# A change to a kernel

A Trainium2 kernel in Tile for eight cores. Each change is traced through the code before it is run; then its result is given, and at the end why.

## The inputs

From the reference program:

~~~python
D_MODEL = 1024
BATCH = 1
SEQ = 256
DEPTH = 2
N_MIXERS = 4
D_FF = 2816
N_MOD = 9
EPS = 1e-6
Q_BLOCK = 128
GRID_W = 64
POOL_WINDOWS = (2, 4, 8, 16)
N_POOL = len(POOL_WINDOWS)
POOL_GROUP = D_MODEL // N_POOL
DIFF_HEADS = 8
DIFF_HEAD_DIM = D_MODEL // DIFF_HEADS // 2
DIFF_V_DIM = 2 * DIFF_HEAD_DIM
ROPE_THETA = 500000.0
ROT_DIM = DIFF_HEAD_DIM // 4
GQA_HEADS = 8
GQA_KV_HEADS = 2
GQA_HEAD_DIM = D_MODEL // GQA_HEADS
GQA_GROUP = GQA_HEADS // GQA_KV_HEADS
GQA_Q_DIM = GQA_HEADS * GQA_HEAD_DIM
GQA_KV_DIM = GQA_KV_HEADS * GQA_HEAD_DIM
AXIAL_THETA = 10000.0
AXIAL_DIM = GQA_HEAD_DIM // 2
CONV_WIDTH = 3
kernel_name = "hybrid_interleaved_adaln_encoder"
_drawn_inputs = setup_float32
def setup_float32(seed: int = 0) -> dict:
    key = jax.random.key(0)
    ks = jax.random.split(key, 24)
    def nrm(k, shape, scale):
        return jax.random.normal(k, shape, jnp.float32) * scale
    D = D_MODEL
    return {
        "x": nrm(ks[0], (BATCH, SEQ, D), 1.0),
        "c": nrm(ks[1], (BATCH, D), 1.0),
        "mod_w": nrm(ks[2], (DEPTH, D, N_MOD * D), 0.5 * D ** -0.5),
        "mod_b": nrm(ks[3], (DEPTH, N_MOD * D), 0.02),
        "norm_g": 1.0 + nrm(ks[4], (DEPTH, 3, D), 0.1),
        "ffn_w_gu": nrm(ks[5], (DEPTH, 2, D, 2 * D_FF), D ** -0.5),
        "ffn_w_down": nrm(ks[6], (DEPTH, 2, D_FF, D), D_FF ** -0.5),
        "pool_w": nrm(ks[7], (N_POOL, POOL_GROUP, POOL_GROUP), POOL_GROUP ** -0.5),
        "pool_scale": 1.0 + nrm(ks[8], (D,), 0.1),
        "diff_w_qkv": nrm(ks[9], (D, 3 * D), D ** -0.5),
        "diff_lambda": nrm(ks[10], (4, DIFF_HEAD_DIM), 0.1),
        "diff_subln_g": 1.0 + nrm(ks[11], (DIFF_V_DIM,), 0.1),
        "diff_w_o": nrm(ks[12], (D, D), D ** -0.5),
        "gqa_w_qkv": nrm(ks[13], (D, GQA_Q_DIM + 2 * GQA_KV_DIM), D ** -0.5),
        "gqa_q_norm_g": 1.0 + nrm(ks[14], (GQA_HEAD_DIM,), 0.1),
        "gqa_k_norm_g": 1.0 + nrm(ks[15], (GQA_HEAD_DIM,), 0.1),
        "gqa_w_o": nrm(ks[16], (D, D), D ** -0.5),
        "conv_w_in": nrm(ks[17], (D, 3 * D), D ** -0.5),
        "conv_w": nrm(ks[18], (CONV_WIDTH, D), CONV_WIDTH ** -0.5),
        "conv_w_out": nrm(ks[19], (D, D), D ** -0.5),
        "final_g": 1.0 + nrm(ks[20], (D,), 0.1),
    }
def setup_float32(seed=0):
    import zlib
    import numpy as np
    out = dict(_drawn_inputs(seed))
    spreads = {}
    factors = {'diff_lambda': 2.956, 'diff_subln_g': 2.836}
    for name, (base, spread) in spreads.items():
        noise = np.random.default_rng([zlib.crc32(name.encode()), seed]).standard_normal(out[name].shape)
        drawn = base * np.exp(spread * noise) if base else spread * noise
        out[name] = __import__('jax').numpy.asarray(drawn.astype(out[name].dtype))
    for name, factor in factors.items():
        out[name] = (out[name] * factor).astype(out[name].dtype)
    return out
def setup_inputs():
    return {k: jnp.asarray(v).astype(jnp.bfloat16) for k, v in setup_float32(0).items()}
~~~

## The kernel

This version passes the check below.

~~~python
import math
import ml_dtypes
import numpy as np
import concourse.bass as bass
from concourse import mybir
F32 = mybir.dt.float32
BF = mybir.dt.bfloat16
I32 = mybir.dt.int32
ACTF = mybir.ActivationFunctionType
OP = mybir.AluOpType
AX = mybir.AxisListType
CORES = ("core_a", "core_b", "hbm")
EPS = 1e-6
FF = 352
LAM_INIT = 0.8 - 0.6 * math.exp(-0.3)
def input_shard_spec():
    return {
        "c": (None, CORES),
        "mod_w": (None, CORES, None),
        "ffn_w_down": (None, None, CORES, None),
        "diff_w_o": (CORES, None),
    }
def _tables():
    ident = np.eye(128, dtype=np.float32)
    rot = np.zeros((128, 128), np.float32)
    for b in (0, 64):
        for d in range(8):
            rot[b + d, b + d + 8] = -1.0
            rot[b + d + 8, b + d] = 1.0
    cb = np.concatenate([ident, rot.T, np.full((128, 128), 1.0 / 1024, np.float32),
                         np.full((128, 128), 1.0 / 128, np.float32), np.zeros((128, 256), np.float32)], axis=1)
    left = np.float32(EPS)
    for k in range(3):
        part = np.float32(ml_dtypes.bfloat16(left))
        cb[k, 512:640] = part
        left = np.float32(left - part)
    cb[0:3, 640:768] = 1.0
    inv = 1.0 / (500000.0 ** (np.arange(0, 16, 2, dtype=np.float64) / 16))
    ang = np.arange(256)[None, :] * inv[:, None]
    cs = np.ones((128, 256), np.float32)
    sn = np.zeros((128, 256), np.float32)
    for b in (0, 64):
        for h in (0, 8):
            cs[b + h:b + h + 8] = np.cos(ang)
            sn[b + h:b + h + 8] = np.sin(ang)
    rope = np.concatenate([cs, sn], axis=1)
    pool = np.zeros((8, 2, 96), np.float32)
    for r in range(8):
        for s in range(2):
            t = 128 * s + 16 * r + np.arange(16)
            for g, w in enumerate((2, 4, 8, 16)):
                cnt = np.clip(t + w // 2, 0, 256) - np.clip(t - w // 2, 0, 256)
                pool[r, s, g * 16:(g + 1) * 16] = 1.0 / cnt
            tw = 128 * s + 16 * r - 8 + np.arange(32)
            pool[r, s, 64:96] = (tw >= 0) & (tw < 256)
    pool = np.repeat(pool.reshape(8, 1, 192), 128, axis=1).reshape(1024, 192)
    return cb.astype(ml_dtypes.bfloat16), rope, np.ascontiguousarray(pool)
def kernel(tc, ins, outs):
    E = mybir.EngineType
    with tc.manual_schedule(engines={E.PE, E.DVE, E.Activation, E.Pool, E.SP}):
        _body(tc, ins, outs)
def _body(tc, ins, outs):
    nc = tc.nc
    v, sc, pe, gp = nc.vector, nc.scalar, nc.tensor, nc.gpsimd
    G = [list(range(8))]
    cb_np, rope_np, pool_np = _tables()
    cb_d = nc.inline_tensor(cb_np, name="cb_tab")
    rope_d = nc.inline_tensor(rope_np, name="rope_tab")
    pool_d = nc.inline_tensor(pool_np, name="pool_tab")
    with (
        tc.sbuf_pool(name="wt", bufs=1) as W,
        tc.sbuf_pool(name="wk", bufs=2) as K,
        tc.psum_pool(name="ps", bufs=3) as PS,
    ):
        def wt(shape, dt, name, tag=None):
            return W.tile(shape, dt, name=name, tag=tag or name)
        def ps_gu(shape=(128, 512), dt=F32):
            return PS.tile(list(shape), dt, name="gu", tag="gu", bufs=5)
        ps_y = ps_gu
        def ps_r(shape=(128, 512), dt=F32):
            return PS.tile(list(shape), dt, name="rd", tag="rd", bufs=1)
        x_sb = wt([128, 2, 1024], BF, "x_sb", "wg11")
        xn = wt([128, 2, 1024], BF, "xn", "wu11")
        xTp = wt([128, 8, 272], BF, "xTp", "wd11")
        h0 = wt([128, 8, 272], BF, "h0", "wqkv")
        c_sb = wt([128, 1], BF, "c_sb")
        lamb = wt([128, 256], BF, "lamb")
        cb = wt([128, 768], BF, "cb")
        tr1 = wt([128, 128], BF, "tr1")
        tr2 = wt([128, 128], BF, "tr2")
        poolt = wt([128, 192], F32, "poolt")
        subg = wt([128, 1], BF, "subg")
        MP = ((0, 16), (16, 32), (48, 24))
        modw = [[None] * 3, [None] * 3]
        wg = [[None, None], [None, None]]
        wu = [[None, None], [None, None]]
        wd = [[None, None], [None, None]]
        late = {}
        def q_mod(l, i):
            b, n = MP[i]
            modw[l][i] = t = wt([128, n * 128], BF, f"modw{l}{i}", f"modw{i}")
            h = n * 64 if n > 16 else n * 128
            for k in range(0, n * 128, h):
                yield h * 128 * 2 / 3.3e5, t[:, k:k + h], ins["mod_w"][l][:, b * 128 + k:b * 128 + k + h]
        def q_gu(l, j, which):
            src = ins["ffn_w_gu"][l][j].rearrange("(c p) f -> p c f", p=128)
            t = (wg, wu)[which]
            t[l][j] = wt([128, 8, FF], BF, f"w{which}{l}{j}", f"w{'gu'[which]}{l}{j}")
            for k in range(0, 8, 4):
                yield 1.1, t[l][j][:, k:k + 4, :], src[:, k:k + 4, bass.ds(pid_s * FF + 2816 * which, FF)]
        def q_d(l, j):
            src = ins["ffn_w_down"][l][j]
            t = wd[l][j] = wt([128, 3, 1024], BF, f"wd{l}{j}")
            yield 1.56, t[:, 0:2, :], src[0:256, :].rearrange("(a p) d -> p a d", p=128)
            yield 0.6, t[0:96, 2, :], src[256:352, :]
        def q_small():
            yield 0.1, tr2[0:72, :], ins["mod_b"][1].rearrange("(b p) -> b p", p=128)
            yield 0.05, tr2[72:80, :], ins["pool_scale"].rearrange("(c p) -> c p", p=128)
            yield 0.05, tr2[80:88, :], ins["final_g"].rearrange("(c p) -> c p", p=128)
            yield 0.3, poolt[:], pool_d[bass.ds(pid_s * 128, 128), :]
            yield 0.2, lamb[:], ins["diff_lambda"].rearrange("a d -> (a d)").partition_broadcast(128)
            yield 0.1, subg[:], ins["diff_subln_g"].rearrange("(p a) -> p a", a=1)
        def q_pool():
            late["pw"] = t = wt([128, 8, 256], BF, "pw")
            yield 1.6, t[:], ins["pool_w"].rearrange("g (k p) e -> p (g k) e", p=128)
        def q_qkv():
            qsrc = ins["diff_w_qkv"].rearrange("(c p) f -> p c f", p=128)
            late["wqkv"] = t = wt([128, 8, 3, 128], BF, "wqkv")
            for i in range(3):
                yield 1.46, t[:, :, i, :], qsrc[:, :, bass.ds(pid_s * 128 + 1024 * i, 128)]
        def q_att():
            late["rope"] = t = wt([128, 512], F32, "rope")
            yield 0.8, t[:], rope_d[:, :]
            late["wo"] = t = wt([128, 1024], BF, "wo")
            yield 0.8, t[:], ins["diff_w_o"][:, :]
        def stream(*gens):
            for key, g in gens:
                for item in g:
                    yield key, item
                done.add(key)
        done = set()
        def pull(gen, budget=1e9, until=None, gate=None):
            while budget > 0 and (until is None or until not in done):
                got = next(gen, None)
                if got is None:
                    break
                _, (cost, o, i) = got
                ld = nc.sync.dma_start(out=o, in_=i)
                budget -= cost
                if gate is not None:
                    tc.add_manual_dep(ld.ins, gate.ins.name,
                                      mybir.DependencyInfo(mybir.DependencyClass.Sync, mybir.DependencyReason.DATA),
                                      reason="the send goes first")
        junk = wt([128, 2], F32, "junk")
        gp.memset(junk[:], 0.0)
        nc.sync.dma_start(out=x_sb[:, 0, :], in_=ins["x"][0][0:128, :])
        sc.dma_start(out=c_sb[:], in_=ins["c"].rearrange("a p -> p a"))
        nc.sync.dma_start(out=x_sb[:, 1, :], in_=ins["x"][0][128:256, :])
        sc.activation(out=junk[:], in_=junk[:], func=ACTF.Silu)
        pull(stream((None, q_mod(0, 0))))
        nc.sync.dma_start(out=cb[:], in_=cb_d[:, :])
        nc.sync.dma_start(out=tr1[0:72, :], in_=ins["mod_b"][0].rearrange("(b p) -> b p", p=128))
        nc.sync.dma_start(out=tr1[72:120, :], in_=ins["norm_g"].rearrange("l n (c p) -> (l n c) p", p=128))
        pid_s = nc.sync.partition_id()
        pid_v = nc.vector.partition_id()
        pull(stream((None, q_gu(0, 0, 1))))
        rest = stream(("gu00", q_gu(0, 0, 0)), ("m01", q_mod(0, 1)), ("wd00", q_d(0, 0)), ("m02", q_mod(0, 2)),
                      ("small", q_small()),
                      ("pw", q_pool()), ("gu01", q_gu(0, 1, 0)), ("gu01", q_gu(0, 1, 1)), ("wd01", q_d(0, 1)),
                      ("m10", q_mod(1, 0)), ("m11", q_mod(1, 1)), ("gu10", q_gu(1, 0, 0)), ("gu10", q_gu(1, 0, 1)),
                      ("wd10", q_d(1, 0)), ("m12", q_mod(1, 2)),
                      ("qkv", q_qkv()), ("att", q_att()), ("gu11", q_gu(1, 1, 0)), ("gu11", q_gu(1, 1, 1)),
                      ("wd11", q_d(1, 1)), ("end", iter(())))
        ident = cb[:, 0:128]
        rotT = cb[:, 128:256]
        ones_d = cb[:, 256:384]
        ones_e = cb[:, 384:512]
        eps3 = cb[0:3, 512:640]
        one3 = cb[0:3, 640:768]
        m_in = [[wt([128, n], F32, f"m_in{l}{i}") for i, (_, n) in enumerate(MP)] for l in range(2)]
        m_out = [[wt([128, 8, n], F32, f"m_out{l}{i}") for i, (_, n) in enumerate(MP)] for l in range(2)]
        rs_w = [32, 16, 16, 16, 16]
        rs_out = [[wt([128, 8, 8, rs_w[i]], BF, f"rs{i}{s}") for s in range(2)] for i in range(5)]
        ag_out = [[wt([128, 8, 8, 16], BF, f"ag{i}{s}") for s in range(2)] for i in range(4)]
        fin_out = [wt([128, 1024], BF, f"fo{s}") for s in range(2)]
        shared = [t[:] for t in fin_out] + [t[:] for a in rs_out + ag_out + m_out for t in a]
        nsem = len(shared)
        with tc.collective(replica_groups=G, shared_outs=shared, sems=nsem) as cc:
            sems = list(cc.sems)
            def send(out, src, last, budget=0.0, until=None, **kw):
                s = sems.pop(0)
                inc = cc.remote_dma_broadcast_einops(out, src, remote_sem=s, **kw)
                pull(rest, budget, until, gate=last)
                cc.wait_inc(s, inc, acquire=[out])
            def gather(out, src, last, budget=0.0):
                send(out, src, last, repeat="R p c w -> S p R c w", budget=budget)
            def scatter(out, src, last, budget=4.6):
                send(out, src, last, rearrange="R p S c w -> S p R c w", budget=budget)
            def need(key):
                pull(rest, until=key)
            def rsqrt(out, m, between=None):
                w = m.shape[-1]
                n = m.shape[0]
                a = K.tile([n, w], F32, name="na_", tag=f"na{n}_{w}")
                v.tensor_scalar(out=out.bitcast(I32), in0=m.bitcast(I32), scalar1=-0.5, scalar2=1594953887.0,
                                op0=OP.mult, op1=OP.add)
                v.tensor_tensor(out=a[:], in0=out, in1=out, op=OP.mult)
                v.tensor_tensor(out=a[:], in0=a[:], in1=m, op=OP.mult)
                if between is not None:
                    between()
                v.scalar_tensor_tensor(out=a[:], in0=a[:], scalar=-2.25330509, in1=a[:], op0=OP.add, op1=OP.mult)
                v.scalar_tensor_tensor(out=out, in0=a[:], scalar=2.28251872, in1=out, op0=OP.add, op1=OP.mult)
            zt = wt([128, 512], BF, "zt")
            v.memset(zt[:], 0.0)
            cact = wt([128, 1], BF, "cact")
            sc.activation(out=cact[:], in_=c_sb[:], func=ACTF.Silu)
            def mod_part(l, i, delay=False, **kw):
                n = MP[i][1]
                p = ps_r()
                for b in range(n):
                    pe.matmul(p[:, b:b + 1], lhsT=modw[l][i][:, b * 128:(b + 1) * 128],
                              rhs=cact[:], start=True, stop=True)
                last = sc.activation(out=m_in[l][i][:], in_=p[:, 0:n], func=ACTF.Copy)
                if delay:
                    return lambda: send(m_out[l][i][:], m_in[l][i][:], last, repeat="R p b -> S p R b", **kw)
                send(m_out[l][i][:], m_in[l][i][:], last, repeat="R p b -> S p R b", **kw)
            mod = [wt([128, 72], F32, f"mod{l}") for l in range(2)]
            def mod_done(l, i):
                b0, n = MP[i]
                v.tensor_reduce(out=mod[l][:, b0:b0 + n], in_=m_out[l][i][:].rearrange("p r b -> p b r"),
                                axis=AX.X, op=OP.add)
                src = pt[l][:, b0:b0 + n]
                v.tensor_tensor(out=mod[l][:, b0:b0 + n], in0=mod[l][:, b0:b0 + n], in1=src, op=OP.add)
                for f, k in ((make_A, 0),) if i == 0 else ((make_G, 0), (make_A, 1)) if i == 1 else ((make_G, 1), (make_A, 2), (make_G, 2)):
                    f(l, k)
            v.memset(xTp[:, :, 0:8], 0.0)
            v.memset(xTp[:, :, 264:272], 0.0)
            v.memset(h0[:, :, 0:8], 0.0)
            v.memset(h0[:, :, 264:272], 0.0)
            ss = wt([128, 2], F32, "ss")
            rst = wt([128, 2], F32, "rst")
            sc.activation(out=xn[:, 0, :], in_=x_sb[:, 0, :], func=ACTF.Square, accum_out=ss[:, 0:1])
            v.scalar_tensor_tensor(out=xn[:, 1, :], in0=x_sb[:, 1, :], scalar=1.0, in1=x_sb[:, 1, :],
                                   op0=OP.mult, op1=OP.mult, accum_out=ss[:, 1:2])
            v.tensor_scalar(out=ss[:], in0=ss[:], scalar1=1.0 / 1024, scalar2=EPS, op0=OP.mult, op1=OP.add)
            rsqrt(rst[:], ss[:])
            for a in range(2):
                v.tensor_scalar(out=xn[:, a, :], in0=x_sb[:, a, :], scalar1=rst[:, a:a + 1], scalar2=None, op0=OP.mult)
            def warm(n, w=512):
                p = ps_gu()
                for _ in range(n):
                    pe.matmul(p[:, 0:w], lhsT=zt[:, 0:128], rhs=zt[:, 0:w], start=True, stop=True)
            warm(12)
            mod_part(0, 0, budget=1e9, until="wd00")
            warm(4)
            pt = [wt([128, n], F32, f"pt{n}") for n in (120, 88)]
            def tabs(t, i, n):
                p = ps_r((128, 1024), BF)
                pe.transpose(p[:, 0:n], t[0:n, :], ident[0:n, 0:n])
                sc.activation(out=pt[i][:], in_=p[:, 0:n], func=ACTF.Copy)
            tabs(tr1, 0, 120)
            xnp = [ps_y((128, 4, 256), BF) for _ in range(2)]
            for a in range(2):
                for c in range(8):
                    pe.transpose(xnp[c // 4][:, c % 4, a * 128:(a + 1) * 128], xn[:, a, c * 128:(c + 1) * 128], ident)
            gT = [[pt[0][:, 72 + (l * 3 + n) * 8:72 + (l * 3 + n) * 8 + 8] for n in range(3)] for l in range(2)]
            pscale = pt[1][:, 72:80]
            fing = pt[1][:, 80:88]
            def blk(l, j):
                return mod[l][:, 8 * j:8 * j + 8]
            A = [[wt([128, 8], F32, f"A{l}{n}") for n in range(3)] for l in range(2)]
            B = [[blk(l, 3 * n) for n in range(3)] for l in range(2)]
            Gt = [[wt([128, 8], F32, f"G{l}{n}") for n in range(3)] for l in range(2)]
            def make_A(l, n):
                v.scalar_tensor_tensor(out=A[l][n][:], in0=blk(l, 3 * n + 1), scalar=1.0, in1=gT[l][n],
                                       op0=OP.add, op1=OP.mult)
            def make_G(l, n):
                g = blk(l, 3 * n + 2)
                if n == 1 and l == 0:
                    v.tensor_tensor(out=Gt[l][n][:], in0=g, in1=pscale, op=OP.mult)
                else:
                    v.tensor_scalar(out=Gt[l][n][:], in0=g, scalar1=0.5 if n != 1 else 1.0, scalar2=None, op0=OP.mult)
            mod_done(0, 0)
            def affine(eng, out, in_, a, b):
                if eng is sc:
                    sc.activation(out=out, in_=in_, func=ACTF.Identity, scale=a, bias=b)
                else:
                    v.tensor_scalar(out=out, in0=in_, scalar1=a, scalar2=b, op0=OP.mult, op1=OP.add)
            for lo, hi in ((0, 136), (136, 256)):
                for c in (0, 4, 1, 5, 2, 6, 3, 7):
                    affine((sc, v)[c // 4], h0[:, c, 8 + lo:8 + hi], xnp[c // 4][:, c % 4, lo:hi],
                           A[0][0][:, c:c + 1], B[0][0][:, c:c + 1])
            xw = [wt([128, 8, 32], BF, f"xw{s}") for s in range(2)]
            def windows():
                for a in range(2):
                    p = ps_y((128, 8, 128), BF)
                    for c in range(8):
                        pe.transpose(p[:, c, :], x_sb[:, a, c * 128:(c + 1) * 128], ident)
                    v.tensor_copy(out=xTp[:, :, 8 + 128 * a:136 + 128 * a], in_=p[:])
                for s in range(2):
                    v.tensor_copy(out=xw[s][:], in_=xTp[:, :, bass.ds(pid_v * 16 + 128 * s, 32)])
            def ffn_gen(hch, n, l, j, ns, i_rs, s, budget=4.6, acts=(0, 2), ahead=0):
                need(f"gu{l}{j}")
                hid = K.tile([128, 3, n], BF, name="hid", tag=f"hid{n}")
                need(f"wd{l}{j}")
                w = 32 if n == 144 else 16
                ys = K.tile([128, 8, 8, w], BF, name="ys", tag="ys")
                ps = {}
                def part(cp, fs, hs=(0, 1)):
                    if cp not in ps:
                        ps[cp] = ps_y()
                    for h in hs:
                        c = 2 * cp + h
                        for f in fs:
                            m = 96 if f == 2 else 128
                            pe.matmul(ps[cp][:, h * n:(h + 1) * n], lhsT=wd[l][j][0:m, f, c * 128:(c + 1) * 128],
                                      rhs=hid[0:m, f, :], start=f == 0, stop=f == 2, skip_group_check=True)
                for f in range(3):
                    m = 96 if f == 2 else 128
                    p = ps_gu()
                    ex = K.tile([128, n], F32, name="ex", tag="ex", bufs=3)
                    for k, wk in ((1, wu[l][j]), (0, wg[l][j])):
                        for c in range(8):
                            pe.matmul(p[0:m, k * n:(k + 1) * n], lhsT=wk[:, c, f * 128:f * 128 + m], rhs=hch(c),
                                      start=c == 0, stop=c == 7)
                        if k == 1:
                            yield
                    sc.activation(out=ex[0:m, :], in_=p[0:m, 0:n], func=ACTF.Silu)
                    if f == 2:
                        for cp in range(ahead):
                            part(cp, (0, 1), (0,))
                    yield
                    v.tensor_tensor(out=hid[0:m, f, :], in0=ex[0:m, :], in1=p[0:m, n:2 * n], op=OP.mult)
                    yield
                for cp in range(4):
                    part(cp, (2,) if cp < ahead else (0, 1, 2), (0,))
                    part(cp, (0, 1, 2), (1,))
                    last = evac(cp in acts, ys, ps[cp], n, cp, Gt[l][ns], w)
                    if cp == 3:
                        scatter(rs_out[i_rs][s][:], ys[:], last, budget)
                    yield
            def evac(act, ys, p, n, cp, gate, w):
                src = p[:, 0:2 * n]
                if act:
                    for h in range(2):
                        c = 2 * cp + h
                        view = bass.AP(src.tensor, src.offset + h * n, [list(src.ap[0]), [16, 8], [1, w]])
                        last = sc.activation(out=ys[:, :, c, :], in_=view, func=ACTF.Copy, scale=gate[:, c:c + 1])
                    return last
                view = bass.AP(src.tensor, src.offset, [list(src.ap[0]), [16, 8], [n, 2], [1, w]])
                g = gate[:, 2 * cp:2 * cp + 2].unsqueeze(1).unsqueeze(3).to_broadcast([128, 8, 2, w])
                return v.tensor_tensor(out=ys[:, :, 2 * cp:2 * cp + 2, :], in0=view, in1=g, op=OP.mult)
            def reduce_psum(rs, w, extra=None, bank=ps_r):
                p = bank((128, 8, w))
                if extra is not None:
                    pe.matmul(p[:], lhsT=ident, rhs=extra, start=True, stop=False)
                for r in range(8):
                    pe.matmul(p[:], lhsT=ident, rhs=rs[:, r, :, :], start=r == 0 and extra is None, stop=r == 7)
                return p
            xps = [PS.tile([128, 8, 16], F32, name=f"xps{s}", tag=f"xps{s}", bufs=1) for s in range(2)]
            def seed(s, x):
                xh = K.tile([128, 8, 16], BF, name="xh", tag="xh")
                xl = K.tile([128, 8, 16], BF, name="xl", tag="xl")
                v.tensor_copy(out=xh[:], in_=x)
                v.tensor_tensor(out=xl[:], in0=x, in1=xh[:], op=OP.subtract)
                pe.matmul(xps[s][:], lhsT=ident, rhs=xh[:], start=True, stop=False)
                pe.matmul(xps[s][:], lhsT=ident, rhs=xl[:], start=False, stop=True)
            def reduce_add(rs, s):
                for r in range(8):
                    pe.matmul(xps[s][:], lhsT=ident, rhs=rs[:, r, :, :], start=False, stop=r == 7,
                              skip_group_check=True)
                return xps[s]
            def bc_c(t, w):
                return t.unsqueeze(2).to_broadcast([128, 8, w])
            hook = [None, None]
            def norm(x, w, a, b, out, sq_act=False):
                sq = K.tile([128, 8, w], BF, name="sq", tag=f"sq{w}")
                if sq_act:
                    sc.activation(out=sq[:], in_=x, func=ACTF.Square)
                else:
                    v.tensor_tensor(out=sq[:], in0=x, in1=x, op=OP.mult)
                xa = K.tile([128, 8, w], F32, name="xa", tag=f"xa{w}")
                v.tensor_tensor(out=xa[:], in0=x, in1=bc_c(a, w), op=OP.mult)
                yield
                p = ps_r((128, w))
                pe.matmul(p[:], lhsT=eps3, rhs=one3[:, 0:w], start=True, stop=False)
                for c in range(8):
                    pe.matmul(p[:], lhsT=ones_d, rhs=sq[:, c, :], start=False, stop=c == 7)
                r = K.tile([128, w], F32, name="rs", tag=f"rs{w}")
                rsqrt(r[:], p[:], lambda: hook[0] and hook[0]())
                yield
                rb = r[:].unsqueeze(1).to_broadcast([128, 8, w])
                if b is None:
                    return v.tensor_tensor(out=out, in0=xa[:], in1=rb, op=OP.mult)
                v.tensor_tensor(out=xa[:], in0=xa[:], in1=rb, op=OP.mult)
                if hook[1] is not None:
                    hook[1]()
                return v.tensor_tensor(out=out, in0=xa[:], in1=b, op=OP.add)
            def norm_gather(x, l, n, i, s, sq_act=False):
                h = K.tile([128, 8, 16], BF, name="hs", tag="hs", bufs=4)
                last = yield from norm(x, 16, A[l][n][:], bc_c(B[l][n], 16), h[:], sq_act)
                gather(ag_out[i][s][:], h[:], last, 6.6 if i == 0 and s == 0 else 0.0)
            def chain(i_rs, s, l, n, i):
                x = reduce_add(rs_out[i_rs][s], s)
                yield from norm_gather(x[:], l, n, i, s, True)
            def final_chain(s):
                x = reduce_add(rs_out[4][s], s)
                sq = K.tile([128, 8, 16], BF, name="sq", tag="sq16")
                sc.activation(out=sq[:], in_=x[:], func=ACTF.Square)
                h = K.tile([128, 8, 16], BF, name="hs", tag="hs", bufs=4)
                v.tensor_tensor(out=h[:], in0=x[:], in1=bc_c(fing, 16), op=OP.mult)
                yield
                pm = ps_r((16, 1))
                pe.matmul(pm[:], lhsT=one3[:, 0:16], rhs=eps3[:, 0:1], start=True, stop=False)
                for c in range(8):
                    pe.matmul(pm[:], lhsT=sq[:, c, :], rhs=ones_d[:, 0:1], start=False, stop=c == 7)
                p0, p1 = ps_gu((16, 4, 128), BF), ps_gu((16, 4, 128), BF)
                for c in range(8):
                    pe.transpose((p0, p1)[c // 4][:, c % 4, :], h[:, c, :], ident)
                r = K.tile([16, 1], F32, name="fr", tag="fr")
                rsqrt(r[:], pm[:])
                yield
                ft = K.tile([16, 8, 128], BF, name="ft", tag="ys")
                sc.activation(out=ft[:, 0:4, :], in_=p0[:], func=ACTF.Copy, scale=r[:])
                last = v.tensor_scalar(out=ft[:, 4:8, :], in0=p1[:], scalar1=r[:], scalar2=None, op0=OP.mult)
                send(fin_out[s][:], ft[:].rearrange("p c d -> p (c d)"), last, repeat="R p f -> S (R p) f")
            pinv = [poolt[:, 96 * s:96 * s + 64].rearrange("p (g t) -> p g t", g=4) for s in range(2)]
            pmask = [poolt[:, 96 * s + 64:96 * s + 96] for s in range(2)]
            def pool_chain(s):
                pw = late["pw"]
                bm = wt([128, 8, 32], F32, f"bm{s}")
                v.tensor_tensor(out=bm[:], in0=bc_c(B[0][1], 32),
                                in1=pmask[s].unsqueeze(1).to_broadcast([128, 8, 32]), op=OP.mult)
                x1 = reduce_psum(rs_out[0][s], 32, xw[s][:], ps_gu)
                h = K.tile([128, 8, 32], F32, name="hw", tag="hw")
                xk = K.tile([128, 8, 16], F32, name="xk", tag="xk")
                g = norm(x1[:], 32, A[0][1][:], bm[:], h[:], sq_act=True)
                next(g)
                sc.activation(out=xk[:], in_=x1[:, :, 8:24], func=ACTF.Copy)
                yield
                yield from g
                t2 = K.tile([128, 8, 32], F32, name="t2", tag="t2")
                t4 = K.tile([128, 6, 32], F32, name="t4", tag="t4")
                t8 = K.tile([128, 4, 32], F32, name="t8", tag="t8")
                t16 = K.tile([128, 2, 16], F32, name="t16", tag="t16")
                v.tensor_tensor(out=t2[:, :, 1:32], in0=h[:, :, 0:31], in1=h[:, :, 1:32], op=OP.add)
                v.tensor_tensor(out=t4[:, :, 2:31], in0=t2[:, 2:8, 1:30], in1=t2[:, 2:8, 3:32], op=OP.add)
                v.tensor_tensor(out=t8[:, :, 4:29], in0=t4[:, 2:6, 2:27], in1=t4[:, 2:6, 6:31], op=OP.add)
                v.tensor_tensor(out=t16[:], in0=t8[:, 2:4, 4:20], in1=t8[:, 2:4, 12:28], op=OP.add)
                d = K.tile([128, 8, 16], F32, name="pd", tag="pd")
                parts = (t2[:, 0:2, 8:24], t4[:, 0:2, 8:24], t8[:, 0:2, 8:24], t16[:])
                for g in range(4):
                    v.tensor_tensor(out=d[:, 2 * g:2 * g + 2, :], in0=parts[g],
                                    in1=pinv[s][:, g, :].unsqueeze(1).to_broadcast([128, 2, 16]), op=OP.mult)
                db = K.tile([128, 8, 16], BF, name="pdb", tag="pdb")
                v.tensor_tensor(out=db[:], in0=d[:], in1=h[:, :, 8:24], op=OP.subtract)
                yield
                p = ps_gu((128, 8, 16))
                for g in range(4):
                    for e in range(2):
                        for k in range(2):
                            pe.matmul(p[:, 2 * g + e, :], lhsT=pw[:, 2 * g + k, e * 128:(e + 1) * 128],
                                      rhs=db[:, 2 * g + k, :], start=k == 0, stop=k == 1)
                x2 = K.tile([128, 8, 16], F32, name="x2", tag="x2")
                v.tensor_tensor(out=x2[:], in0=p[:], in1=bc_c(Gt[0][1][:], 16), op=OP.mult)
                v.tensor_tensor(out=x2[:], in0=x2[:], in1=xk[:], op=OP.add)
                yield from norm_gather(x2[:], 0, 2, 0, s)
                yield
                seed(s, x2[:])
            def hcols(i, s):
                return lambda c: ag_out[i][s][:, :, c, :]
            def run(*order):
                for g in order:
                    next(g, None)
            def pair(f, ch, mid=None, done=None):
                run(f, f, f, f)
                if done is not None:
                    done()
                run(ch, f)
                hook[0] = lambda: run(f)
                run(ch)
                hook[0] = None
                run(f, f)
                later = mid() if mid is not None else None
                hook[1] = lambda: run(f)
                run(ch)
                hook[1] = None
                if later is not None:
                    later()
                for g in (ch, f):
                    for _ in g:
                        pass
            fa = ffn_gen(lambda c: h0[:, c, 0:144], 144, 0, 0, 0, 0, 0, 6.0)
            run(*[fa] * 9)
            mod_part(0, 1, budget=1e9, until="small")
            windows()
            mod_done(0, 1)
            run(*[fa] * 4)
            fb = ffn_gen(lambda c: h0[:, c, 128:272], 144, 0, 0, 0, 0, 1, 4.6, acts=(0, 1, 2, 3))
            run(*[fb] * 9)
            tabs(tr2, 1, 88)
            need("m02")
            mod_part(0, 2)
            need("pw")
            pa = pool_chain(0)
            run(pa, fb, fb, pa, fb, fb, pa)
            mod_done(0, 2)
            pb = pool_chain(1)
            run(pa, pa, pb, pa, pb)
            warm(5)
            run(pb)
            fa = ffn_gen(hcols(0, 0), 128, 0, 1, 2, 1, 0, 2.0)
            run(fa, fa, fa, fa, pb, fa, fa, pb, fa, pb, fa, fa)
            def mods(l, i, delay=True):
                need(f"m{l}{i}")
                return mod_part(l, i, delay)
            mods(1, 0, False)
            run(pa)
            run(*[fa] * 4)
            run(pb)
            mod_done(1, 0)
            pair(ffn_gen(hcols(0, 1), 128, 0, 1, 2, 1, 1, ahead=3), chain(1, 0, 1, 0, 1), lambda: mods(1, 1))
            pair(ffn_gen(hcols(1, 0), 128, 1, 0, 0, 2, 0, ahead=3), chain(1, 1, 1, 0, 1), lambda: mods(1, 2), lambda: mod_done(1, 1))
            lprod = K.tile([128, 2, 64], F32, name="lprod")
            lsum = K.tile([128, 2], F32, name="lsum")
            lexp = K.tile([128, 2], F32, name="lexp")
            nlam = wt([128, 1], F32, "nlam")
            lv = lamb[:].rearrange("p (a b d) -> p a b d", a=2, b=2)
            v.tensor_tensor(out=lprod[:], in0=lv[:, :, 0, :], in1=lv[:, :, 1, :], op=OP.mult)
            v.tensor_reduce(out=lsum[:], in_=lprod[:], axis=AX.X, op=OP.add)
            qz = [wt([128, 2, 128], BF, f"qz{s}") for s in range(2)]
            kz = wt([128, 256], BF, "kz")
            vz = [wt([128, 128], BF, f"vz{s}") for s in range(2)]
            gsub = wt([128, 1], F32, "gsub")
            v.tensor_scalar(out=gsub[:], in0=subg[:], scalar1=1.0 - LAM_INIT, scalar2=None, op0=OP.mult)
            for s in range(2):
                v.memset(qz[s][:], 0.0)
            pair(ffn_gen(hcols(1, 1), 128, 1, 0, 0, 2, 1, ahead=3), chain(2, 0, 1, 1, 2))
            need("att")
            wqkv, rope, wo = late["wqkv"], late["rope"], late["wo"]
            wos = wt([128, 1024], BF, "wos", "wo_s")
            sc.activation(out=lexp[:], in_=lsum[:], func=ACTF.Exp)
            def qkv(s):
                hc = hcols(2, s)
                pk, pq, pv = ps_gu(), ps_y(), ps_gu()
                for i, p in ((1, pk), (0, pq), (2, pv)):
                    if i == 2:
                        yield
                    for c in range(8):
                        pe.matmul(p[:, 0:128], lhsT=wqkv[:, c, i, :], rhs=hc(c), start=c == 0, stop=c == 7)
                    if i == 2:
                        break
                    qk = K.tile([128, 128], BF, name="qk", tag=f"qk{i}")
                    if i == 1:
                        kk = qk
                        v.tensor_copy(out=kk[:], in_=pk[:, 0:128])
                    else:
                        qq = qk
                        sc.activation(out=qq[:], in_=pq[:, 0:128], func=ACTF.Copy, scale=0.125)
                    if i == 0:
                        cs = rope[:, s * 128:s * 128 + 128]
                        sn = rope[:, 256 + s * 128:256 + s * 128 + 128]
                        for src, qside in ((kk, False), (qq, True)):
                            pr = ps_gu((128, 128))
                            pe.matmul(pr[:], lhsT=rotT, rhs=src[:], start=True, stop=True)
                            t1 = K.tile([128, 128], F32, name="qt1", tag="qt1")
                            t2 = K.tile([128, 128], F32, name="qt2", tag="qt2")
                            v.tensor_tensor(out=t1[:], in0=src[:], in1=cs, op=OP.mult)
                            v.tensor_tensor(out=t2[:], in0=pr[:], in1=sn, op=OP.mult)
                            if not qside:
                                v.tensor_tensor(out=kz[:, s * 128:s * 128 + 128], in0=t1[:], in1=t2[:], op=OP.add)
                                yield
                            else:
                                for h in range(2):
                                    q = slice(64 * h, 64 * h + 64)
                                    v.tensor_tensor(out=qz[s][q, h, :], in0=t1[q, :], in1=t2[q, :], op=OP.add)
                vt = K.tile([128, 128], BF, name="vt", tag="vt")
                sc.activation(out=vt[:], in_=pv[:, 0:128], func=ACTF.Copy)
                pvt = ps_y((128, 128), BF)
                pe.transpose(pvt[:], vt[:], ident)
                yield
                sc.activation(out=vz[s][:], in_=pvt[:], func=ACTF.Copy)
            def attend(s):
                p = ps_gu((128, 2, 256))
                for h in range(2):
                    pe.matmul(p[:, h, :], lhsT=qz[s][:, h, :], rhs=kz[:], start=True, stop=True)
                yield
                nm = K.tile([128, 2], F32, name="nm", tag="nm")
                for h in range(2):
                    v.tensor_reduce(out=nm[:, h:h + 1], in_=p[:, h, :], axis=AX.X, op=OP.max, negate=True)
                yield
                P = K.tile([128, 2, 256], BF, name="P", tag="xa32")
                sm = K.tile([128, 2], F32, name="sm", tag="sm")
                for h in range(2):
                    sc.activation(out=P[:, h, :], in_=p[:, h, :], func=ACTF.Exp, bias=nm[:, h:h + 1],
                                  accum_out=sm[:, h:h + 1])
                yield
                rc = K.tile([128, 2], F32, name="rc", tag="rc")
                v.reciprocal(out=rc[:], in_=sm[:])
                dg = K.tile([128, 2, 128], BF, name="dg", tag="dg")
                v.tensor_scalar(out=dg[:, 0, :], in0=ident, scalar1=rc[:, 0:1], scalar2=None, op0=OP.mult)
                v.tensor_scalar(out=dg[:, 1, :], in0=ident, scalar1=rc[:, 1:2], scalar2=nlam[:], op0=OP.mult, op1=OP.mult)
                yield
                pa = ps_gu((128, 2, 128))
                for k in range(2):
                    for h in range(2):
                        pe.matmul(pa[:, k, :], lhsT=P[:, h, k * 128:(k + 1) * 128], rhs=dg[:, h, :], start=h == 0, stop=h == 1)
                aT = K.tile([128, 2, 128], BF, name="aT", tag="aT")
                v.tensor_copy(out=aT[:], in_=pa[:])
                yield
                po = ps_gu((128, 128))
                for k in range(2):
                    pe.matmul(po[:], lhsT=aT[:, k, :], rhs=vz[k][:], start=k == 0, stop=k == 1)
                oq = K.tile([128, 128], F32, name="oq", tag="oq")
                so = K.tile([128, 1], F32, name="so", tag="so")
                sc.activation(out=oq[:], in_=po[:], func=ACTF.Square, accum_out=so[:])
                yield
                ro = K.tile([128, 1], F32, name="ro", tag="ro")
                v.tensor_scalar(out=so[:], in0=so[:], scalar1=1.0 / 128, scalar2=EPS, op0=OP.mult, op1=OP.add)
                rsqrt(ro[:], so[:], lambda: hook[0] and hook[0]())
                on = K.tile([128, 128], BF, name="on", tag="on")
                v.tensor_scalar(out=on[:], in0=po[:], scalar1=ro[:], scalar2=None, op0=OP.mult)
                yield
                pt_ = ps_r((128, 128), BF)
                pe.transpose(pt_[:], on[:], ident)
                onT = K.tile([128, 128], BF, name="onT", tag="onT")
                sc.activation(out=onT[:], in_=pt_[:], func=ACTF.Copy)
                yield
                y = K.tile([128, 8, 8, 16], BF, name="ys", tag="ys")
                for cp in (1, 0, 3, 2):
                    p = (ps_y, ps_gu)[cp % 2]()
                    for h in range(2):
                        c = 2 * cp + h
                        pe.matmul(p[:, h * 128:(h + 1) * 128], lhsT=wos[:, c * 128:(c + 1) * 128], rhs=onT[:], start=True, stop=True)
                    last = evac(cp in (0, 2), y, p, 128, cp, Gt[1][1], 16)
                scatter(rs_out[3][s][:], y[:], last)
            qa = qkv(0)
            run(qa, qa, qa, qa)
            v.tensor_scalar(out=wos[:], in0=wo[:], scalar1=gsub[:], scalar2=None, op0=OP.mult)
            v.tensor_tensor(out=nlam[:], in0=lexp[:, 1:2], in1=lexp[:, 0:1], op=OP.subtract)
            v.tensor_scalar(out=nlam[:], in0=nlam[:], scalar1=-LAM_INIT, scalar2=None, op0=OP.add)
            cb2 = chain(2, 1, 1, 1, 2)
            run(cb2, cb2, cb2, cb2)
            mod_done(1, 2)
            warm(7)
            qb = qkv(1)
            run(qb)
            aa, ab = attend(0), attend(1)
            run(aa, aa, qb, aa, ab, qb, aa, ab, ab, qb, aa, ab, aa)
            hook[0] = lambda: run(ab)
            run(aa)
            hook[0] = None
            run(ab, aa, ab, aa, ab, ab)
            ca = chain(3, 0, 1, 2, 3)
            cb2 = chain(3, 1, 1, 2, 3)
            run(ca)
            sc.activation(out=junk[:], in_=nlam[:].to_broadcast([128, 2]), func=ACTF.Silu)
            run(ca, ca, ca)
            run(*[cb2] * 4)
            fa = ffn_gen(hcols(3, 0), 128, 1, 1, 2, 4, 0, 0.0)
            warm(4)
            for _ in fa:
                pass
            fb = ffn_gen(hcols(3, 1), 128, 1, 1, 2, 4, 1, 0.0)
            fin = final_chain(0)
            run(fb, fb, fb, fb, fb, fb, fin, fb, fin, fb, fin, fb, fb, fb, fb, fb)
            nc.sync.dma_start(out=outs[0][0][0:128, :], in_=fin_out[0][:])
            for _ in final_chain(1):
                pass
            nc.sync.dma_start(out=outs[0][0][128:256, :], in_=fin_out[1][:])
~~~

## The check

Each version is built for the chip and then run in the instruction-level simulator with its race detector on. The run must end, and the outputs must be finite and agree with the reference within bounds. A version can fail by a data race, a semaphore race, a deadlock, NaN or inf, wrong values, a read of memory that it has not written, or a refusal by the build. The simulator fills memory that was never written with NaN and refuses most reads of bytes that still belong to an earlier tile. Tile gives a tile its slot at its first write; tiles of one tag take their slots in the order in which the code first writes them, while other ready work may be reordered; a deadlock over slots is found when the kernel is built.

## Change 1, to the kernel above

~~~diff
--- before.py
+++ after.py
@@ -139,10 +139,14 @@
                     yield key, item
                 done.add(key)
         done = set()
+        held = []
         def pull(gen, budget=1e9, until=None, gate=None):
             while budget > 0 and (until is None or until not in done):
-                got = next(gen, None)
+                got = held.pop() if held else next(gen, None)
                 if got is None:
+                    break
+                if until is not None and until in done:
+                    held.append(got)
                     break
                 _, (cost, o, i) = got
                 ld = nc.sync.dma_start(out=o, in_=i)
@@ -166,9 +170,9 @@
         pull(stream((None, q_gu(0, 0, 1))))
         rest = stream(("gu00", q_gu(0, 0, 0)), ("m01", q_mod(0, 1)), ("wd00", q_d(0, 0)), ("m02", q_mod(0, 2)),
                       ("small", q_small()),
-                      ("pw", q_pool()), ("gu01", q_gu(0, 1, 0)), ("gu01", q_gu(0, 1, 1)), ("wd01", q_d(0, 1)),
-                      ("m10", q_mod(1, 0)), ("m11", q_mod(1, 1)), ("gu10", q_gu(1, 0, 0)), ("gu10", q_gu(1, 0, 1)),
-                      ("wd10", q_d(1, 0)), ("m12", q_mod(1, 2)),
+                      ("pw", q_pool()), ("gu01", q_gu(0, 1, 1)), ("gu01", q_gu(0, 1, 0)),
+                      ("m1", q_mod(1, 0)), ("m1", q_mod(1, 1)), ("wd01", q_d(0, 1)), ("m1", q_mod(1, 2)),
+                      ("gu10", q_gu(1, 0, 1)), ("gu10", q_gu(1, 0, 0)), ("wd10", q_d(1, 0)),
                       ("qkv", q_qkv()), ("att", q_att()), ("gu11", q_gu(1, 1, 0)), ("gu11", q_gu(1, 1, 1)),
                       ("wd11", q_d(1, 1)), ("end", iter(())))
         ident = cb[:, 0:128]
@@ -177,13 +181,15 @@
         ones_e = cb[:, 384:512]
         eps3 = cb[0:3, 512:640]
         one3 = cb[0:3, 640:768]
-        m_in = [[wt([128, n], F32, f"m_in{l}{i}") for i, (_, n) in enumerate(MP)] for l in range(2)]
-        m_out = [[wt([128, 8, n], F32, f"m_out{l}{i}") for i, (_, n) in enumerate(MP)] for l in range(2)]
+        m_in = [[wt([128, n], F32, f"m_in{i}") for i, (_, n) in enumerate(MP)]]
+        m_out = [[wt([128, 8, n], F32, f"m_out{i}") for i, (_, n) in enumerate(MP)]]
+        m_in1 = wt([128, 72], F32, "m_in1")
+        m_out1 = wt([128, 8, 72], F32, "m_out1")
         rs_w = [32, 16, 16, 16, 16]
         rs_out = [[wt([128, 8, 8, rs_w[i]], BF, f"rs{i}{s}") for s in range(2)] for i in range(5)]
         ag_out = [[wt([128, 8, 8, 16], BF, f"ag{i}{s}") for s in range(2)] for i in range(4)]
         fin_out = [wt([128, 1024], BF, f"fo{s}") for s in range(2)]
-        shared = [t[:] for t in fin_out] + [t[:] for a in rs_out + ag_out + m_out for t in a]
+        shared = [t[:] for t in fin_out] + [t[:] for a in rs_out + ag_out + m_out + [[m_out1]] for t in a]
         nsem = len(shared)
         with tc.collective(replica_groups=G, shared_outs=shared, sems=nsem) as cc:
             sems = list(cc.sems)
@@ -214,24 +220,28 @@
             v.memset(zt[:], 0.0)
             cact = wt([128, 1], BF, "cact")
             sc.activation(out=cact[:], in_=c_sb[:], func=ACTF.Silu)
-            def mod_part(l, i, delay=False, **kw):
-                n = MP[i][1]
+            def mod_all(l, parts, m_in, m_out, **kw):
                 p = ps_r()
-                for b in range(n):
-                    pe.matmul(p[:, b:b + 1], lhsT=modw[l][i][:, b * 128:(b + 1) * 128],
-                              rhs=cact[:], start=True, stop=True)
-                last = sc.activation(out=m_in[l][i][:], in_=p[:, 0:n], func=ACTF.Copy)
-                if delay:
-                    return lambda: send(m_out[l][i][:], m_in[l][i][:], last, repeat="R p b -> S p R b", **kw)
-                send(m_out[l][i][:], m_in[l][i][:], last, repeat="R p b -> S p R b", **kw)
+                n = 0
+                for i in parts:
+                    for b in range(MP[i][1]):
+                        pe.matmul(p[:, n:n + 1], lhsT=modw[l][i][:, b * 128:(b + 1) * 128],
+                                  rhs=cact[:], start=True, stop=True)
+                        n += 1
+                last = sc.activation(out=m_in[:], in_=p[:, 0:n], func=ACTF.Copy)
+                send(m_out[:], m_in[:], last, repeat="R p b -> S p R b", **kw)
+            def mod_part(l, i, **kw):
+                mod_all(l, (i,), m_in[l][i], m_out[l][i], **kw)
             mod = [wt([128, 72], F32, f"mod{l}") for l in range(2)]
             def mod_done(l, i):
-                b0, n = MP[i]
-                v.tensor_reduce(out=mod[l][:, b0:b0 + n], in_=m_out[l][i][:].rearrange("p r b -> p b r"),
+                b0, n = MP[i] if l == 0 else (0, 72)
+                mo = m_out[l][i] if l == 0 else m_out1
+                v.tensor_reduce(out=mod[l][:, b0:b0 + n], in_=mo[:].rearrange("p r b -> p b r"),
                                 axis=AX.X, op=OP.add)
                 src = pt[l][:, b0:b0 + n]
                 v.tensor_tensor(out=mod[l][:, b0:b0 + n], in0=mod[l][:, b0:b0 + n], in1=src, op=OP.add)
-                for f, k in ((make_A, 0),) if i == 0 else ((make_G, 0), (make_A, 1)) if i == 1 else ((make_G, 1), (make_A, 2), (make_G, 2)):
+                todo = (((make_A, 0),), ((make_G, 0), (make_A, 1)), ((make_G, 1), (make_A, 2), (make_G, 2)))
+                for f, k in todo[i] if l == 0 else todo[0] + todo[1] + todo[2]:
                     f(l, k)
             v.memset(xTp[:, :, 0:8], 0.0)
             v.memset(xTp[:, :, 264:272], 0.0)
@@ -239,9 +249,13 @@
             v.memset(h0[:, :, 264:272], 0.0)
             ss = wt([128, 2], F32, "ss")
             rst = wt([128, 2], F32, "rst")
-            sc.activation(out=xn[:, 0, :], in_=x_sb[:, 0, :], func=ACTF.Square, accum_out=ss[:, 0:1])
-            v.scalar_tensor_tensor(out=xn[:, 1, :], in0=x_sb[:, 1, :], scalar=1.0, in1=x_sb[:, 1, :],
-                                   op0=OP.mult, op1=OP.mult, accum_out=ss[:, 1:2])
+            sh = wt([128, 2, 2], F32, "sh")
+            for a in range(2):
+                sc.activation(out=xn[:, a, 0:512], in_=x_sb[:, a, 0:512], func=ACTF.Square, accum_out=sh[:, 0, a:a + 1])
+                v.scalar_tensor_tensor(out=xn[:, a, 512:1024], in0=x_sb[:, a, 512:1024], scalar=1.0,
+                                       in1=x_sb[:, a, 512:1024], op0=OP.mult, op1=OP.mult,
+                                       accum_out=sh[:, 1, a:a + 1])
+            v.tensor_tensor(out=ss[:], in0=sh[:, 0, :], in1=sh[:, 1, :], op=OP.add)
             v.tensor_scalar(out=ss[:], in0=ss[:], scalar1=1.0 / 1024, scalar2=EPS, op0=OP.mult, op1=OP.add)
             rsqrt(rst[:], ss[:])
             for a in range(2):
@@ -250,7 +264,7 @@
                 p = ps_gu()
                 for _ in range(n):
                     pe.matmul(p[:, 0:w], lhsT=zt[:, 0:128], rhs=zt[:, 0:w], start=True, stop=True)
-            warm(12)
+            warm(8)
             mod_part(0, 0, budget=1e9, until="wd00")
             warm(4)
             pt = [wt([128, n], F32, f"pt{n}") for n in (120, 88)]
@@ -299,7 +313,7 @@
                     v.tensor_copy(out=xTp[:, :, 8 + 128 * a:136 + 128 * a], in_=p[:])
                 for s in range(2):
                     v.tensor_copy(out=xw[s][:], in_=xTp[:, :, bass.ds(pid_v * 16 + 128 * s, 32)])
-            def ffn_gen(hch, n, l, j, ns, i_rs, s, budget=4.6, acts=(0, 2), ahead=0):
+            def ffn_gen(hch, n, l, j, ns, i_rs, s, budget=4.6, acts=(0, 2), ahead=0, order=tuple(range(8))):
                 need(f"gu{l}{j}")
                 hid = K.tile([128, 3, n], BF, name="hid", tag=f"hid{n}")
                 need(f"wd{l}{j}")
@@ -320,9 +334,9 @@
                     p = ps_gu()
                     ex = K.tile([128, n], F32, name="ex", tag="ex", bufs=3)
                     for k, wk in ((1, wu[l][j]), (0, wg[l][j])):
-                        for c in range(8):
+                        for c in order:
                             pe.matmul(p[0:m, k * n:(k + 1) * n], lhsT=wk[:, c, f * 128:f * 128 + m], rhs=hch(c),
-                                      start=c == 0, stop=c == 7)
+                                      start=c == order[0], stop=c == order[7])
                         if k == 1:
                             yield
                     sc.activation(out=ex[0:m, :], in_=p[0:m, 0:n], func=ACTF.Silu)
@@ -363,6 +377,7 @@
                 xl = K.tile([128, 8, 16], BF, name="xl", tag="xl")
                 v.tensor_copy(out=xh[:], in_=x)
                 v.tensor_tensor(out=xl[:], in0=x, in1=xh[:], op=OP.subtract)
+                yield
                 pe.matmul(xps[s][:], lhsT=ident, rhs=xh[:], start=True, stop=False)
                 pe.matmul(xps[s][:], lhsT=ident, rhs=xl[:], start=False, stop=True)
             def reduce_add(rs, s):
@@ -466,7 +481,7 @@
                 v.tensor_tensor(out=x2[:], in0=x2[:], in1=xk[:], op=OP.add)
                 yield from norm_gather(x2[:], 0, 2, 0, s)
                 yield
-                seed(s, x2[:])
+                yield from seed(s, x2[:])
             def hcols(i, s):
                 return lambda c: ag_out[i][s][:, :, c, :]
             def run(*order):
@@ -490,7 +505,7 @@
                 for g in (ch, f):
                     for _ in g:
                         pass
-            fa = ffn_gen(lambda c: h0[:, c, 0:144], 144, 0, 0, 0, 0, 0, 6.0)
+            fa = ffn_gen(lambda c: h0[:, c, 0:144], 144, 0, 0, 0, 0, 0, 6.0, order=(4, 5, 0, 6, 1, 7, 2, 3))
             run(*[fa] * 9)
             mod_part(0, 1, budget=1e9, until="small")
             windows()
@@ -503,24 +518,24 @@
             mod_part(0, 2)
             need("pw")
             pa = pool_chain(0)
-            run(pa, fb, fb, pa, fb, fb, pa)
+            run(pa, fb, pa, fb, fb, fb)
+            warm(12)
+            run(pa)
             mod_done(0, 2)
             pb = pool_chain(1)
-            run(pa, pa, pb, pa, pb)
-            warm(5)
-            run(pb)
-            fa = ffn_gen(hcols(0, 0), 128, 0, 1, 2, 1, 0, 2.0)
-            run(fa, fa, fa, fa, pb, fa, fa, pb, fa, pb, fa, fa)
-            def mods(l, i, delay=True):
-                need(f"m{l}{i}")
-                return mod_part(l, i, delay)
-            mods(1, 0, False)
-            run(pa)
+            run(pa, pa, pa, pb)
+            warm(4)
+            run(pb, pb, pa)
+            fa = ffn_gen(hcols(0, 0), 128, 0, 1, 2, 1, 0, 0.0)
+            run(*[fa] * 8)
+            run(pb, fa, pb, pb, pb)
             run(*[fa] * 4)
-            run(pb)
+            run(pa, pb)
+            need("m1")
+            mod_all(1, (0, 1, 2), m_in1, m_out1, budget=4.6)
             mod_done(1, 0)
-            pair(ffn_gen(hcols(0, 1), 128, 0, 1, 2, 1, 1, ahead=3), chain(1, 0, 1, 0, 1), lambda: mods(1, 1))
-            pair(ffn_gen(hcols(1, 0), 128, 1, 0, 0, 2, 0, ahead=3), chain(1, 1, 1, 0, 1), lambda: mods(1, 2), lambda: mod_done(1, 1))
+            pair(ffn_gen(hcols(0, 1), 128, 0, 1, 2, 1, 1, ahead=3), chain(1, 0, 1, 0, 1))
+            pair(ffn_gen(hcols(1, 0), 128, 1, 0, 0, 2, 0, ahead=3), chain(1, 1, 1, 0, 1))
             lprod = K.tile([128, 2, 64], F32, name="lprod")
             lsum = K.tile([128, 2], F32, name="lsum")
             lexp = K.tile([128, 2], F32, name="lexp")
@@ -641,7 +656,6 @@
             v.tensor_scalar(out=nlam[:], in0=nlam[:], scalar1=-LAM_INIT, scalar2=None, op0=OP.add)
             cb2 = chain(2, 1, 1, 1, 2)
             run(cb2, cb2, cb2, cb2)
-            mod_done(1, 2)
             warm(7)
             qb = qkv(1)
             run(qb)
~~~

### Trace

1. Hunks in order.
   - `pull` gains `held`, a list for an item fetched after `until` is done.
   - `rest` is reordered, and the three layer-1 modulation loads share the key `m1`.
   - Layer-1 `m_in`/`m_out` become `m_in1` [128,72] and `m_out1` [128,8,72]; the shared list changes.
   - `mod_all` replaces `mod_part`'s body (bank `rd`), and `mod_done` handles layer 1 at once.
   - The square sum is split over ACT and DVE through `sh`.
   - `warm(12)` becomes `warm(8)`.
   - `ffn_gen` takes `order`; the first `fa` uses (4,5,0,6,1,7,2,3).
   - `seed` becomes a generator with one yield.
   - The pool and FFN interleave is rewritten, one `mod_all(1,...)` is added, and later `mods`/`mod_done` calls go.

2. `held`: can an item be lost or stay unissued when needed? `mod_part(0,0, until="wd00")` fetches gu00, m01 and wd00; fetching m02's first item adds `wd00` to `done`, and that item goes to `held`. The next call, `mod_part(0,1, until="small")`, pops it first, issues both m02 pieces and all six small loads, then holds pw's item. Every item up to the key is issued, and the held one belongs to a later key. At the end of the stream `next` gives None and the loop breaks. Nothing is dropped.

3. The key `m1` is suspicious: `done.add(key)` runs after the first of its three generators, so `need("m1")` may return with `modw[1][2]` unloaded. The budgets decide.
   - `fa` scatter, 6.0: pw 1.6 and four gu01 pieces at 1.1 leave about 0.0.
   - `fb` scatter, 4.6: modw10 costs 2048*256/3.3e5 = 1.59, modw11 is two such pieces; after two 1.42 remains, so the third goes.
   - `pa`'s gather (`i == 0 and s == 0`), 6.6: wd01 1.56 + 0.6 leaves 4.44; two modw12 pieces at 1.19 leave 2.06; two gu10 pieces follow.

   A rounding residue of the first budget would only move loads earlier. That gather is in `pa`'s sixth step, before `mod_all(1,...)`. So all three tiles are written first; `need("m1")` is a no-op.

4. Other repeated keys. `gu01` is done after its up weights, yet both halves precede wd01 in the stream and `need("wd01")` closes that. `need("wd10")` likewise covers both gu10 halves, and `need("wd11")` covers gu11. For the pool, pw went out in `fa`'s scatter.

5. Slots reused by loads. `modw12` takes tag `modw2` from `modw02`, whose only readers are `mod_part(0,2)`'s matmuls, traced before `pa` starts. `modw10` and `modw11` likewise follow their layer-0 readers. The first qkv load, reached in `mod_all`'s 4.6 (1.1+1.1+1.56+0.6 leaves 0.24), takes `h0`'s slot; `fb`'s reads of `h0` are over. gu11's first piece takes `x_sb`'s slot after `windows()`. Each gated SP load points back to an earlier instruction, so no cycle forms there.

6. Semaphores. `shared` has 2 fin, 10 rs, 8 ag, 3 `m_out` and 1 `m_out1`, which is 24. Sends: layer-0 parts 3, `mod_all(1)` 1, scatters 2+2+2+2+2 = 10, gathers 8, final 2, also 24. `sems.pop(0)` therefore never runs dry or reuses one, and the order is equal on all cores. `m_out + [[m_out1]]` stays a list of lists.

7. `mod_all`: 16+32+24 = 72 columns of one 512-column fp32 bank, each a complete start/stop matmul. A later start clears bits but not data, as the Trainium skill's PSUM page states, so earlier columns survive. ACT copies [128,72] to `m_in1`; the repeat delivers [128,8,72]. `mod_done(1,0)` reduces into `mod[1][:, 0:72]`, adds `pt[1][:, 0:72]` (filled by `tabs(tr2, 1, 88)`), then makes A0, G0, A1, G1, A2 and G2. Each comes before its first use, so the removed `mod_done(1,1)` and `(1,2)` leave no unwritten tile. No remaining caller uses `delay` or `m_in[1]`.

8. `sh`: ACT writes `sh[:, 0, a]` and DVE `sh[:, 1, a]`, for a = 0 and 1; all four values exist before the add into `ss`. The `xn` halves are scratch, overwritten by the later `tensor_scalar`, and Tile tracks both. The sum is the same 1024 squares.

9. `order`: start is at c = 4, stop at c = 3, all eight chunks occur once. `h0` columns 0:144 are written by the first affine range (8 to 144) plus the zero margin. The two groups of the bank run one after the other, so the second start does no harm.

10. `pool_chain` now needs eight resumptions: x1; its norm bank; pooling; x2; second norm bank; gather; seed copies; seed matmuls.
    - `pa`: two among the `fb` steps, one after `warm(12)`, three in the next run, one before the FFN, one at the end: 8.
    - `pb`: one, then two, then four around `fa`'s ninth step, then one: 8.

    Step 4 of `pa` needs `Gt[0][1]`, and step 6's finish needs `B[0][2]`; `mod_done(0, 2)` stands before both. `hcols(0,0)` is gathered before `fa` starts and `hcols(0,1)` before the pair.

11. Slots across the new yield. `xh` and `xl` have two buffers: `pa` writes one set in step 7, `pb` the other, and both are read in step 8; no third allocation intervenes. `xk` and `x2` also have just two users. `rd` has one buffer, but each norm bank is written and its last read (`a * m`) traced in the same resumption.
    For `gu`, x1 and the pool product are fully read within their step; when `pb` takes its product bank, only `fa`'s f=2 bank is still open, out of five. `fa`'s eight steps end after f=2's Silu, the ninth multiplies, then four steps do the projection: 13 in all. No slot waits on a later reader.

12. Is the delayed seed early enough for accumulation? `xps[s]` receives `xh` with start and then `xl`; both finish in `run(pa, pb)`, ahead of `chain(1, 0, ...)` and `chain(1, 1, ...)`, whose matmuls accumulate on set bits. TensorE writes land in issue order by the Trainium skill's PSUM page, and each `xps` tile has its own bank. The values agree with the former order.

13. Forecast: no fault is found. The riskiest new access is `mod_all(1, ...)` reading `modw[1][2]` under a key that is done too early; `gather(..., 6.6 if i == 0 and s == 0 else 0.0)` closes it by issuing those loads first. Residual doubt lies in library behaviour of the larger broadcast.

Verdict before the run: it passes the check (chance of passing: 90 in 100).

### Result

The version deadlocked.

~~~text
concourse.bass_interp.DeadlockException: Deadlock detected!
Tile m_out1_141 (needed by I-163, InstRemoteDMABroadcastHostgenTriggerAnt from kernel.py::194) is waiting for a slot of tag 'm_out1' (without tag= or offset=, a tile's tag is its name) of pool 'wt' (bufs=1); all of that tag's slots are held by m_out1_138.
If the tiles on a line above must be live at the same time, raise bufs= for their tag or give some of them another tag.
Core 0, ins I-164, InstRegisterAlu from kernel.py::194 deadlocked waiting for instruction I-163, InstRemoteDMABroadcastHostgenTriggerAnt from kernel.py::194 to start in instruction I-164
Core 0, ins I-219, InstRemoteDMABroadcastHostgenTriggerAnt from kernel.py::198 deadlocked waiting for instruction I-163, InstRemoteDMABroadcastHostgenTriggerAnt from kernel.py::194 to complete in instruction I-219
Core 0, ins I-219, InstRemoteDMABroadcastHostgenTriggerAnt from kernel.py::198 deadlocked waiting for instruction I-164, InstRegisterAlu from kernel.py::194 to start in instruction I-219
Core 0, ins I-230, InstRemoteWaitInc from kernel.py::200 deadlocked waiting for instruction I-219, InstRemoteDMABroadcastHostgenTriggerAnt from kernel.py::198 to complete in instruction I-230
Core 0, ins I-230, InstRemoteWaitInc from kernel.py::200 deadlocked waiting for instruction I-163, InstRemoteDMABroadcastHostgenTriggerAnt from kernel.py::194 to start in instruction I-230
Core 0, ins I-271, InstTensorReduce from kernel.py::239 deadlocked waiting for instruction I-230, InstRemoteWaitInc from kernel.py::200 to complete in instruction I-271
Core 0, ins I-272, InstTensorTensor from kernel.py::242 deadlocked waiting for instruction I-271, InstTensorReduce from kernel.py::239 to complete in instruction I-272
Core 0, ins I-273, InstTensorScalarPtr from kernel.py::289 deadlocked waiting for instruction I-272, InstTensorTensor from kernel.py::242 to complete in instruction I-273
[cut]
~~~

## Trying a fix

The message says that `m_out1_141` waits for the one slot of tag `m_out1`, held by `m_out1_138`. `wt` sets `tag=tag or name` in pool `wt` with `bufs=1`. The changed list names its tiles `f"m_out{i}"`, so `i == 1` yields `m_out1`, a [128, 8, 32] tile; the new `m_out1 = wt([128, 8, 72], ...)` takes the same name. Both are in `shared`, so opening the collective, line 194 and I-163, needs both at once. The first send, I-219 at line 198, its `wait_inc`, I-230, and `mod_done`'s reduce, I-271, queue behind it. The log is cut after I-273. The change dropped the layer digit that kept names distinct. The repair tried here gives the layer-1 tile its own tag. `m_in1` repeats the slip and is renamed too. Renaming only the two single tiles leaves the lists alone.

~~~diff
--- before.py
+++ after.py
@@ -184,6 +184,6 @@
         m_in = [[wt([128, n], F32, f"m_in{i}") for i, (_, n) in enumerate(MP)]]
         m_out = [[wt([128, 8, n], F32, f"m_out{i}") for i, (_, n) in enumerate(MP)]]
-        m_in1 = wt([128, 72], F32, "m_in1")
-        m_out1 = wt([128, 8, 72], F32, "m_out1")
+        m_in1 = wt([128, 72], F32, "m_in_all1")
+        m_out1 = wt([128, 8, 72], F32, "m_out_all1")
         rs_w = [32, 16, 16, 16, 16]
         rs_out = [[wt([128, 8, 8, rs_w[i]], BF, f"rs{i}{s}") for s in range(2)] for i in range(5)]
~~~

Each shared output now has its own slot, so the collective can open. The `m_out` tiles again total 2 * 72 * 8 * 4 = 4608 bytes per partition, as in the passing kernel, and the `m_in` tiles 576; only `sh` adds space. There are still 24 semaphores and 24 sends. The remaining risk is a fault that the early deadlock hid, in the new load order, `held` or the interleave; recounting found none. Chance of passing: 90 in 100.

The patched version passed the check.

The patch cures the fault for the check: the run passed, so with distinct tags the collective opens, and the check showed no second fault behind it. It adds no order and keeps all of the change. The `m_out_all1` line was never run without the `m_in_all1` line, so the run does not prove the latter needed; without it the two `m_in` tiles would likely have shared one slot in turn. The patched version was not run on a chip.

## Why change 1 failed

A default tag makes the name string the slot. Two tiles that share a tag with one slot may not be live together, and every entry of `shared_outs` is claimed when the collective opens. The layer-0 tile still has its fill by `mod_part(0, 1)` and its read by `mod_done(0, 1)` ahead, inside that collective, so it cannot give up its slot first. Before the change, `f"m_out{l}{i}"` protected these lines.

On a chip. The build stops while the instructions are being ordered, so no program exists and nothing reaches a chip.

The trace in hindsight. Step 1 listed the new tiles with their shapes but never compared their name strings with those of the renamed lists. Step 6 counted 24 entries in `shared`, which is right, but a count of entries is not a count of slots. Step 7 followed data into `m_out1` as if it were its own buffer.

Expanding the list name over its three entries, `m_out0`, `m_out1`, `m_out2`, would have shown the clash.

Step 5 treated slot reuse only for tags that loads fill, and step 11 only for pool `K` and the PSUM tags. Step 13's forecast that there is no fault was false. It named the early `m1` key as riskiest; that place closes as step 3 says.

Step 10's count of eight resumptions for each pool chain holds, and so does step 11's 13 for `fa`.

To carry over. When a change adds or renames tiles whose tag defaults to the name, expand every formatted name and compare the strings with the other tags in that pool. A shared tag needs at least as many slots as it has tiles that must be live at once; tiles that are listed together in `shared_outs` must all be live at once.
